# A change to a kernel

A Trainium2 kernel in Tile. Each change is traced through the code before it is run; then its result is given, and at the end why.

## The inputs

From the reference program:

~~~python
D_MODEL = 1024
BATCH = 1
SEQ = 2048
DEPTH = 1
DEC_BATCH = 8
DEC_SEQ = 1
PAST_LEN = 16384
PAGE_SIZE = 128
MIX_WIDTH = D_MODEL
MLSTM_WIDTH = MIX_WIDTH // 2
POOL_WIDTH = MIX_WIDTH - MLSTM_WIDTH
N_HEADS = 4
HEAD_DIM = MLSTM_WIDTH // N_HEADS
POOL_WINDOWS = (2, 4, 8, 16)
N_POOL_GROUPS = len(POOL_WINDOWS)
POOL_GROUP_DIM = POOL_WIDTH // N_POOL_GROUPS
POOL_BUF = max(POOL_WINDOWS) - 1
D_FF = 4 * D_MODEL
CHUNK = 64
EPS = 1e-6
IN_COLS = 4 * MLSTM_WIDTH + 2 * N_HEADS + POOL_WIDTH
kernel_name = "hymba_mlstm_pool_adaln_step"
_drawn_inputs = setup_inputs
def setup_inputs(seed: int = 0) -> dict:
    key = jax.random.key(seed)
    ks = jax.random.split(key, 24)
    nrm = jax.random.normal
    f32 = jnp.float32
    d = {}
    d['x_prompt'] = nrm(ks[0], (BATCH, SEQ, D_MODEL), f32)
    d['x_sample'] = nrm(ks[1], (DEC_BATCH, DEC_SEQ, D_MODEL), f32)
    d['c_prompt'] = nrm(ks[2], (BATCH, D_MODEL), f32)
    d['c_sample'] = nrm(ks[3], (DEC_BATCH, D_MODEL), f32)
    d['state_C'] = nrm(ks[4], (DEPTH, DEC_BATCH, N_HEADS, HEAD_DIM, HEAD_DIM), f32) * HEAD_DIM ** -0.5
    d['state_n'] = nrm(ks[5], (DEPTH, DEC_BATCH, N_HEADS, HEAD_DIM), f32) * 0.5
    d['state_m'] = nrm(ks[6], (DEPTH, DEC_BATCH, N_HEADS), f32)
    d['state_pool'] = nrm(ks[7], (DEPTH, DEC_BATCH, POOL_BUF, POOL_WIDTH), f32)
    d['w_ada'] = nrm(ks[8], (DEPTH, D_MODEL, 6 * D_MODEL), f32) * D_MODEL ** -0.5
    d['b_ada'] = nrm(ks[9], (DEPTH, 6 * D_MODEL), f32) * 0.02
    d['g_pre1'] = 1.0 + 0.05 * nrm(ks[10], (DEPTH, D_MODEL), f32)
    d['g_post1'] = 1.0 + 0.05 * nrm(ks[11], (DEPTH, D_MODEL), f32)
    d['w_in'] = nrm(ks[12], (DEPTH, D_MODEL, IN_COLS), f32) * D_MODEL ** -0.5
    d['b_ig'] = 0.1 * nrm(ks[13], (DEPTH, N_HEADS), f32)
    d['b_fg'] = jnp.linspace(3.0, 6.0, N_HEADS, dtype=f32)[None, :] + 0.1 * nrm(ks[14], (DEPTH, N_HEADS), f32)
    d['g_head'] = 1.0 + 0.05 * nrm(ks[15], (DEPTH, HEAD_DIM), f32)
    d['w_pool'] = nrm(ks[16], (DEPTH, N_POOL_GROUPS, POOL_GROUP_DIM, POOL_GROUP_DIM), f32) * POOL_GROUP_DIM ** -0.5
    d['pool_scale'] = 0.5 + 0.1 * nrm(ks[17], (DEPTH, POOL_WIDTH), f32)
    d['w_out'] = nrm(ks[18], (DEPTH, MIX_WIDTH, D_MODEL), f32) * MIX_WIDTH ** -0.5
    d['g_pre2'] = 1.0 + 0.05 * nrm(ks[19], (DEPTH, D_MODEL), f32)
    d['g_post2'] = 1.0 + 0.05 * nrm(ks[20], (DEPTH, D_MODEL), f32)
    d['w_up'] = nrm(ks[21], (DEPTH, D_MODEL, D_FF), f32) * D_MODEL ** -0.5
    d['w_down'] = nrm(ks[22], (DEPTH, D_FF, D_MODEL), f32) * D_FF ** -0.5
    return d
def setup_inputs(seed=0):
    import zlib
    import numpy as np
    out = dict(_drawn_inputs(seed))
    spreads = {}
    factors = {'g_head': 2.814}
    for name, (base, spread) in spreads.items():
        noise = np.random.default_rng([zlib.crc32(name.encode()), seed]).standard_normal(out[name].shape)
        drawn = base * np.exp(spread * noise) if base else spread * noise
        out[name] = __import__('jax').numpy.asarray(drawn.astype(out[name].dtype))
    for name, factor in factors.items():
        out[name] = (out[name] * factor).astype(out[name].dtype)
    return out
~~~

## The kernel

This version passes the check below. Parts that the changes do not touch are left out, as marked.

~~~python
from contextlib import ExitStack
import concourse.bass as bass
import concourse.tile as tile
from concourse import mybir
from concourse._compat import with_exitstack
F32 = mybir.dt.float32
F32R = mybir.dt.float32r
BF16 = mybir.dt.bfloat16
I32 = mybir.dt.int32
AF = mybir.ActivationFunctionType
ALU = mybir.AluOpType
AX = mybir.AxisListType
PSUM = bass.MemoryType.PSUM
DRAM = bass.MemoryType.DRAM
P = 128
D = 1024
KT = D // P
H = 4
HD = 128
WM = H * HD
NS = 8
T = 512
NCH = T // P
TS = T + NS
UC = 256
# ... lines 26 to 29 left out
WARM_UP = 10
LOADED = 3
DFF = 4 * D
# ... lines 33 to 36 left out
        self.engine, self.tc, self.pinned = engine, tc, pinned
# ... lines 38 to 53 left out
):
# ... lines 55 to 58 left out
    S = x_prompt.shape[1]
    NB = S // T
# ... lines 61 to 64 left out
    w_ada_v = w_ada[0].rearrange("(k p) n -> p k n", p=P)
    w_in_v = w_in[0].rearrange("(k p) n -> p k n", p=P)
    w_out_v = w_out[0].rearrange("(k p) n -> p k n", p=P)
    w_up_v = w_up[0].rearrange("(k p) n -> p k n", p=P)
    w_down_v = w_down[0].rearrange("(k p) n -> p k n", p=P)
    const = ctx.enter_context(tc.tile_pool(name="const", bufs=1))
    acts = ctx.enter_context(tc.tile_pool(name="acts", bufs=3))
    wts = ctx.enter_context(tc.tile_pool(name="wts", bufs=4))
    rows = ctx.enter_context(tc.tile_pool(name="rows", bufs=2))
    small = ctx.enter_context(tc.tile_pool(name="small", bufs=3))
    dram = ctx.enter_context(tc.tile_pool(name="dram", bufs=1, space=DRAM))
# ... lines 76 to 78 left out
    def mm_bank():
        return bank("mm", 3)
    def tr_bank():
        return bank("tr", 2)
    def ml_bank():
        return bank("ml", 3)
    ident = const.tile([P, P], F32, name="ident")
# ... lines 86 to 92 left out
    def split(dst_hi, dst_lo, src, hi_eng=None):
        if hi_eng is None or hi_eng is act:
            act.copy(out=dst_hi, in_=src)
        else:
            hi_eng.tensor_copy(out=dst_hi, in_=src)
        dve.tensor_tensor(out=dst_lo, in0=src, in1=dst_hi.bitcast(F32), op=ALU.subtract)
    def fetch_unit(view):
        nk, n = view.shape[1:]
        raw = wts.tile([P, KT, UC], F32, name="raw", bufs=2)
        rv = raw.rearrange("p a b -> p (a b)")[:, :nk * n].rearrange("p (a b) -> p a b", b=n)
        sync.dma_start(out=rv, in_=view)
        return rv
    def split_unit(rv, gates=False):
        nk, n = rv.shape[1:]
        pieces = []
        m = 2 * UC // n
        for i in range(nk // m):
            hi = wts.tile([P, 2, UC + 8], F32R, name="whi", bufs=6)
            lo = wts.tile([P, 2, UC + 8], F32R, name="wlo", bufs=6)
# ... lines 112 to 114 left out
            split(hv[:, :, :n], lv[:, :, :n], rv[:, m * i:m * i + m, :])
            if gates:
                pool.tensor_copy(out=hv[:, :, n:], in_=gate_w[0][:, m * i:m * i + m])
                pool.tensor_copy(out=lv[:, :, n:], in_=gate_w[1][:, m * i:m * i + m])
            pieces += [(hv[:, kk], lv[:, kk]) for kk in range(m)]
        return pieces
    V0, O0, G0, U0 = 2 * WM, 3 * WM, 4 * WM, 4 * WM + 2 * H
    SH1, SC1, GA1, SH2, SC2, GA2 = (range(i * D // UC, (i + 1) * D // UC) for i in range(6))
    cols2 = [*SH2, *SC2]
    n_later = max(NB - 1, 1)
# ... lines 125 to 148 stand in the diff
                    yield next(up)
                for j in range(D // UC):
                    if b == 0:
                        yield cut(w_down_v[:, c * KT:(c + 1) * KT], 0, j)
                    else:
                        k0, hf = c * KT + j % 2 * 4, j // 2
                        yield w_down_v[:, k0:k0 + 4, hf * 512:(hf + 1) * 512]
    units_ahead, fetched = weight_units(), []
    def prefetch():
        unit = next(units_ahead, None)
        if unit is not None:
            fetched.append(fetch_unit(unit))
    def next_unit(gates=False):
        unit = split_unit(fetched.pop(0), gates)
        prefetch()
        return unit
    steps = []
    def tick():
        while steps:
            try:
                next(steps[0])
                return
            except StopIteration:
                steps.pop(0)
# ... lines 173 to 175 left out
    def proj(jobs, unit, xh, xl, w_stationary, order=None, ticks=0):
        order = order or (range(KT),)
        k_first, k_last = order[0][0], order[-1][-1]
        def step(out, a, b, j, k):
# ... lines 180 to 182 left out
            mh = xh[k // 4][:, k % 4, a:b]
            ml = xl[k // 4][:, k % 4, a:b]
# ... lines 185 to 200 left out
        for _ in range(3):
# ... lines 202 to 208 left out
    NM = NS + 1
    QP = 32
    NR = 3 * QP + NM + 1
    sel = const.tile([NR, NM], F32, name="sel")
# ... lines 213 to 224 left out
    sh_c = const.tile([P, 2, KT, NM], F32, name="sh_c")
    sc_c = const.tile([P, 2, KT, NM], F32, name="sc_c")
# ... lines 227 to 230 left out
    pscale = vcol[:, 16:20]
    def mod(raw, rt):
        mp = mm_bank()[:, :UC]
        for k0 in range(0, KT, 4):
# ... lines 235 to 237 left out
        act.copy(out=rt[:NR - 1], in_=mp[:NR - 1])
    def mod_load(u):
        raw = fetched.pop(0)
        rt = small.tile([NR, UC], F32, name="rt", bufs=2)
# ... lines 242 to 244 left out
    def cols_out(part, c0, rt):
# ... lines 246 to 250 left out
        k0 = c0 % D // P
# ... lines 252 to 257 left out
    def mod_cols(part, u):
        raw, rt = mod_load(u)
        return lambda: mod(raw, rt), lambda: cols_out(part, u * UC, rt)
    ga_sd = dram.tile([2, NS, D], F32, name="ga_sd")
    def mod_rows(part, u, g_post, ga_b):
        raw, rt = mod_load(u)
        c0 = u * UC % D
# ... lines 265 to 274 left out
    extras, late = [], []
# ... lines 276 to 285 left out
    def load_rows(src, p):
        xt = rows.tile([P, D], F32, name="xt", bufs=3)
        sync.dma_start(out=xt[:p], in_=src)
        return xt
    def scale_rows(xt, p, pin=False):
        junk = rows.tile([P, D], BF16, name="junk", bufs=1)
        ssq = small.tile([P, 1], F32, name="ssq")
# ... lines 293 to 303 left out
    def prenorm_steps(part, tiles, sample, xh, xl):
# ... lines 305 to 308 left out
        if sample is not None:
            tp = tr_bank()
# ... lines 311 to 318 left out
        for half in range(2):
            if half:
                xts = ahead + [scale_rows(load_rows(tiles[3], P), P, part == 0)]
                yield
                yield
            for k2 in range(KT // 2):
                tp = tr_bank().rearrange("p (k t) -> p k t", k=2)
                for kk in range(2):
                    k = 2 * k2 + kk
                    for i, xt in enumerate(xts):
                        pe.transpose(tp[:, kk, i * P:(i + 1) * P], xt[:, k * P:(k + 1) * P], ident)
                for kk in range(2):
                    k = 2 * k2 + kk
                    yt = rows.tile([P, TS // 2], F32, name="yt", bufs=2)[:, :2 * P]
                    act.activation(out=yt, in_=tp[:, kk], func=AF.Identity,
                                   scale=sc_c[:, part, k, 0:1], bias=sh_c[:, part, k, 0:1])
                    a = half * 2 * P
                    split(xh[k // 4][:, k % 4, a:a + 2 * P], xl[k // 4][:, k % 4, a:a + 2 * P], yt, hi_eng=dve)
                if half == 0 and k2 == 1:
                    ahead.append(scale_rows(load_rows(tiles[2], P), P, part == 0))
                yield
    def post_norm(halves, tmp, p, res, ga, dst):
        xt = rows.tile([P, D], F32, name="xt", bufs=3)
        sync.dma_start(out=xt[:p], in_=res)
        junk = rows.tile([P, D], BF16, name="junk", bufs=1)
        sq = small.tile([P, 2], F32, name="sq2", bufs=5)
        hw = D // 2
        for i, src in enumerate(halves):
            act.activation(out=junk[:p, i * hw:(i + 1) * hw], in_=src, func=AF.Square, accum_out=sq[:p, i:i + 1])
        ssq = small.tile([P, 1], F32, name="ssq")
        dve.tensor_tensor(out=ssq[:p], in0=sq[:p, 0:1], in1=sq[:p, 1:2], op=ALU.add)
        r = rsqrt_mean(ssq[:p], D, p, 1)
        for i, src in enumerate(halves):
            sl = slice(i * hw, (i + 1) * hw)
# ... lines 353 to 359 stand in the diff
        ssq = small.tile([P, 1], F32, name="ssq")
        dve.tensor_reduce(out=ssq[:p], in_=sq[:p], op=ALU.add, axis=AX.X)
        r = rsqrt_mean(ssq[:p], D, p, 1)
# ... lines 363 to 369 stand in the diff
        return [x1_d[b * T + i * P:b * T + (i + 1) * P] for i in range(NCH)]
    def y_tiles(b):
        return [y_d[b * T + i * P:b * T + (i + 1) * P] for i in range(NCH)]
    def spans(b):
        return [(0, TS // 2), (TS // 2, TS)] if b == 0 else [(0, T)]
    with tc.tile_pool(name="start", bufs=1) as sp0:
        c_t = sp0.tile([NM, D], F32, name="c_t")
        e_t = sp0.tile([P, KT, NM], F32, name="e_t")
        sync.dma_start(out=c_t[0:1], in_=c_prompt)
        sync.dma_start(out=c_t[1:NM], in_=c_sample)
        first = [u for i in range(D // UC) for u in (i, D // UC + i)]
        raws = {}
        def load_first(us):
            for u in us:
                raws[u] = sp0.tile([P, KT, UC], F32, name="raw0", bufs=6)
                sync.dma_start(out=raws[u], in_=w_ada_v[:, :, u * UC:(u + 1) * UC])
        xrows = [rows.tile([P, D], F32, name="xt", bufs=3) for _ in range(3)]
        xrows += [sp0.tile([P, D], F32, name=n) for n in ("x3", "xs")]
# ... lines 388 to 394 stand in the diff
        sync.dma_start(out=vec_in[8:16], in_=g_pre2[0].rearrange("(k p) -> k p", p=P))
        sync.dma_start(out=vec_in[16:20], in_=pool_scale[0].rearrange("(k p) -> k p", p=P))
# ... lines 397 to 415 stand in the diff
        cv = cps[:, :KT * NM].rearrange("p (k n) -> p k n", n=NM)
        cT = scT[:, :, :NM]
        act.activation(out=e_t, in_=cv, func=AF.Tanh, scale=0.5)
        dve.scalar_tensor_tensor(out=e_t, in0=e_t, scalar=1.0, in1=cv, op0=ALU.add, op1=ALU.mult)
        dve.tensor_scalar(out=cT, in0=e_t, scalar1=0.5, scalar2=None, op0=ALU.mult)
        vps = tr_bank()
        pe.transpose(vps[:, 0:24], vec_in, ident[:24, :24])
# ... lines 423 to 425 left out
        def square_first(tiles):
            ssq = small.tile([P, H], F32, name="hq")
            pool.memset(ssq, 1.0)
            for n, i in enumerate(tiles):
                p = P if i < NCH else NS
                junk = rows.tile([P, D], BF16, name="junk", bufs=1)
                act.activation(out=junk[:p], in_=xrows[i][:p], func=AF.Square, accum_out=ssq[:p, n:n + 1])
            return ssq
        def scale_first(tiles, ssq):
            r = rsqrt_mean(ssq, D, P, H)
            for n, i in enumerate(tiles):
                p = P if i < NCH else NS
                dve.tensor_scalar(out=xrows[i][:p], in0=xrows[i][:p], scalar1=r[:p, n:n + 1], scalar2=None,
                                  op0=ALU.mult)
# ... lines 440 to 446 stand in the diff
                act.copy(out=xT[:, 4 * hf:4 * hf + 4, i * P:i * P + p], in_=tp)
        xh0 = [acts.tile([P, 4, TS], F32R, name="hi4") for _ in range(2)]
        xl0 = [acts.tile([P, 4, TS], F32R, name="lo4") for _ in range(2)]
        def modulate(k):
# ... lines 451 to 462 stand in the diff
                a, p = (t * P, P) if t < NCH else (T, NS)
                for k in (2 * i, 2 * i + 1):
                    (wh, wl), mh, ml = unit[k % 2], *(x[k // 4][:, k % 4, a:a + p] for x in (xh0, xl0))
                    for n, (l, r) in enumerate([(mh, wh), (mh, wl), (ml, wh)]):
                        pe.matmul(out, lhsT=l, rhs=r, start=k == n == 0 and t % 2 == 0,
                                  stop=k == KT - 1 and n == 2 and (t % 2 == 1 or t == NCH))
        pairs = [(first[i], first[i + 1]) for i in range(0, len(first), 2)]
        def rt_of(u):
            return bias[:, u * UC:(u + 1) * UC]
        def cols(i, which):
            u = pairs[i][which]
            cols_out(0, u * UC, rt_of(u))
        pinned.append(True)
        early, rest = range(2), range(2, NCH + 1)
        v = [v_pair(i) for i in range(len(pairs))]
# ... lines 478 to 516 stand in the diff
        prefetch()
        prefetch()
        x_cur = (xh0, xl0)
    with tc.tile_pool(name="p1c", bufs=1) as p1c, tc.tile_pool(name="p1", bufs=1) as p1:
        selh = p1c.tile([36, H, P], F32R, name="selh")
        selh_f = p1.tile([36, H, P], F32, name="kw", bufs=2)
        pool.memset(selh_f, 0.0)
        for off in (0, 32):
# ... lines 525 to 527 left out
        e127 = p1c.tile([P, P], F32, name="e127")
# ... lines 529 to 531 left out
        ones8 = p1c.tile([NS, P], F32, name="ones8")
        pool.memset(ones8, 1.0)
        zrow = p1c.tile([H, P], F32, name="zrow")
        pool.memset(zrow, 0.0)
        pool.memset(selh_f, 0.0)
        rhls, quads = [], []
        for i in range(2):
            rhl = p1c.tile([36, P], F32R, name=f"rhl{i}")
            dve.tensor_copy(out=rhl, in_=selh_f[:, 0])
            rhls.append(rhl)
# ... lines 542 to 549 stand in the diff
            dve.tensor_scalar(out=icnt[:, g], in0=icnt[:, g], scalar1=float(w), scalar2=None, op0=ALU.min)
        dve.reciprocal(out=icnt, in_=icnt)
        msel = p1c.tile([NS * BUF, H, NS], F32, name="msel")
        pool.memset(msel, 1.0)
        for g, w in enumerate(WINDOWS):
            pool.affine_select(out=msel[:, g], in_=msel[:, g], pattern=[[-BUF, NS]], base=-(BUF + 1 - w),
                               channel_multiplier=1, compare_op=ALU.is_ge, fill=0.0)
            pool.affine_select(out=msel[:, g], in_=msel[:, g], pattern=[[BUF, NS]], base=BUF - 1,
                               channel_multiplier=-1, compare_op=ALU.is_ge, fill=0.0)
        C = p1c.tile([P, H, HD + 1], F32, name="C")
        pool.memset(C, 0.0)
        m_init = p1c.tile([H, 1], F32, name="m_init")
        pool.memset(m_init, 0.0)
        ucar = p1c.tile([P, H, BUF], F32, name="ucar")
        pool.memset(ucar, 0.0)
        vt = p1c.tile([P, NCH, H, HD + 1], F32, name="vt")
        pool.memset(vt[:, :, :, HD:], 1.0)
        vs = p1c.tile([NS, H, HD + 1], F32, name="vs")
        pool.memset(vs[:, :, HD:], 1.0)
        gs = p1c.tile([NS, 2 * H], F32, name="gs")
        ga_b = [p1c.tile([P, 512], F32, name=f"ga1b{i}") for i in range(2)]
        def logsig(out, x, p, shape):
            e = small.tile([P] + shape, F32, name="lse")[:p]
            dve.scalar_tensor_tensor(out=e, in0=x, scalar=-1.0, in1=x, op0=ALU.mult, op1=ALU.max)
            act.activation(out=e, in_=e, func=AF.Exp, scale=-1.0)
            act.activation(out=e, in_=e, func=AF.Ln, bias=one_t[:p])
            dve.scalar_tensor_tensor(out=out, in0=x, scalar=0.0, in1=e, op0=ALU.min, op1=ALU.subtract)
        def head_out(num, em, p, hv, junk):
            nd = small.tile([P, H], F32, name="nd")[:p]
            den = num[:, :, HD]
# ... lines 580 to 588 left out
        def head_mix(hv, p, sig, mh, ml, a):
            tp = tr_bank()[:, :H * p].rearrange("p (h t) -> p h t", h=H)
# ... lines 591 to 597 left out
        def sample_heads(q, k, hvs):
            sm = p1.tile([NS, H], F32, name="s_m")
            sync.dma_start(out=sm, in_=state_m[0])
            lf = small.tile([NS, H], F32, name="s_lf")
# ... lines 602 to 604 left out
            dve.tensor_tensor(out=g, in0=lf, in1=sm, op=ALU.add)
# ... lines 606 to 609 left out
            dve.tensor_tensor(out=w, in0=ig, in1=m, op=ALU.subtract)
            act.activation(out=w, in_=w, func=AF.Exp)
            a = p1.tile([NS, H], F32, name="s_a")
            dve.tensor_tensor(out=a, in0=g, in1=m, op=ALU.subtract)
            act.activation(out=a, in_=a, func=AF.Exp)
            em = p1.tile([NS, H], F32, name="s_em")
            act.activation(out=em, in_=m, func=AF.Exp, scale=-1.0)
            amask = p1.tile([NS, NS, H], F32, name="s_am")
            dve.tensor_tensor(out=amask, in0=a[:, None, :].broadcast_to([NS, NS, H]),
                              in1=ident[:NS, :NS, None].broadcast_to([NS, NS, H]), op=ALU.mult)
            bp = ml_bank()
            pe.matmul(bp[:, :NS * H], lhsT=ones8, rhs=amask.rearrange("p a b -> p (a b)"), start=True, stop=True)
            ab = p1.tile([P, NS, H], F32, name="s_ab")
            act.copy(out=ab, in_=bp[:, :NS * H].rearrange("p (a b) -> p a b", b=H))
            prod = p1.tile([P, H, NS], F32, name="s_prod")
            dve.tensor_tensor(out=prod, in0=q[:, :, T:], in1=k[:, :, T:], op=ALU.mult)
            sp = ml_bank()
            for h in range(H):
                pe.matmul(sp[:NS, h:h + 1], lhsT=prod[:, h], rhs=one_t, start=True, stop=True)
            s = p1.tile([NS, H], F32, name="s_s")
            dve.tensor_tensor(out=s, in0=sp[:NS, :H], in1=w, op=ALU.mult)
# ... lines 631 to 639 stand in the diff
                dve.tensor_copy(out=qm[:, b, :, b], in_=q[:, :, T + b])
            nt = p1.tile([NS * H, HD], F32, name="s_nt")
            sync.dma_start(out=nt, in_=state_n[0].rearrange("b h d -> (b h) d"))
            npz = tr_bank()
            pe.transpose(npz[:, :NS * H], nt, ident[:NS * H, :NS * H])
            nT = p1.tile([P, NS, H], F32, name="s_nT")
            dve.tensor_copy(out=nT, in_=npz[:, :NS * H].rearrange("p (a b) -> p a b", b=H))
# ... lines 647 to 698 stand in the diff
            act.copy(out=nts, in_=np2[:NS * H, :HD])
            sync.dma_start(out=n_sample[0].rearrange("b h d -> (b h) d"), in_=nts)
            hv = num[:, :, :HD]
            head_out(num, em, NS, hv, p1.tile([P, H, HD], F32, name="kw", bufs=2)[:NS])
            hvs.append(hv)
# ... lines 704 to 709 stand in the diff
            def v_out(j, vp, i, p):
                dst = vt[:, i] if i < NCH else vs
                act.copy(out=dst[:, 2 * j:2 * j + 2, :HD], in_=vp[:, :UC].rearrange("p (h d) -> p h d", h=2))
                if j == 1:
                    dst = gz[:, i] if i < NCH else gs
                    dve.tensor_tensor(out=dst, in0=vp[:, UC:], in1=bgate[:p], op=ALU.add)
            todo = [(i, P, i * P) for i in range(NCH)] + ([(NCH, NS, T)] if b == 0 else [])
            for j in range(2):
                if j == 0 and b == 0:
                    for vp, (i, p, _) in zip(v_first, todo):
# ... lines 720 to 723 left out
                n = UC + 2 * H if j == 1 else UC
                for grp in (todo[:2], todo[2:]):
                    vps = [mm_bank()[:p, :n] for _, p, _ in grp]
                    proj([(vp, a, a + p, None) for vp, (_, p, a) in zip(vps, grp)], unit, xh, xl, False,
                         None if j else (LOW, HIGH))
                    for vp, (i, p, _) in zip(vps, grp):
                        v_out(j, vp, i, p)
                finish()
            logsig(gz[:, :, H:], gz[:, :, H:], P, [NCH, H])
            q = p1.tile([P, H, TS], F32, name="q")
            k = p1.tile([P, H, TS], F32, name="k")
            def chunk_gates(c, m_init):
                rhl, quad = rhls[c % 2], quads[c % 2]
                gp = tr_bank()
                pe.transpose(gp[:H, 0:P], gz[:, c, H:], ident)
                pe.transpose(gp[:H, P:2 * P], gz[:, c, :H], ident)
                lf = p1.tile([H, 2, P], F32, name="lf", bufs=1)
                act.copy(out=lf, in_=gp[:H, :2 * P].rearrange("p (a t) -> p a t", a=2))
# ... lines 742 to 768 left out
            def chunk_weights(c):
# ... lines 770 to 777 left out
                wp = ml_bank().rearrange("p (h t) -> p h t", h=H)
# ... lines 779 to 791 left out
                kp = tr_bank().rearrange("p (h t) -> p h t", h=H)
                for h in range(H):
                    pe.transpose(kp[:, h], k[:, h, t0:t1], ident)
                kw = p1.tile([P, H, HD], F32, name="kw", bufs=2)
# ... lines 796 to 803 left out
            def chunk_heads(c, w, ae):
                t0, t1 = c * P, (c + 1) * P
                num = p1.tile([P, H, HD + 1], F32, name="num", bufs=2)
# ... lines 807 to 812 left out
                for g in range(2):
                    qc = ml_bank()[:, :2 * (HD + 1)].rearrange("p (h e) -> p h e", h=2)
# ... lines 815 to 823 left out
            def chunk_state(c, kw, al):
                for g in range(2):
                    up = ml_bank()[:, :2 * (HD + 1)].rearrange("p (h e) -> p h e", h=2)
# ... lines 827 to 870 left out
            def u_or_o(dst, off, func, scale, j0=0, j1=2):
                for j in range(j0, j1):
                    unit = next_unit()
                    finish = start_extra()
                    for jj in range(2):
                        for s0, s1 in sps:
                            mp = mm_bank()[:, :s1 - s0]
                            proj([(mp, s0, s1, jj)], unit, xh, xl, True, None, 1 if b == 0 and dst is uext else 2)
                            act.activation(out=dst[:, 2 * j + jj, off + s0:off + s1], in_=mp, func=func, scale=scale)
                    finish()
            u_or_o(uext, BUF, AF.Copy, 1.0)
            mh = [None, p1.tile([P, 4, TS], F32R, name="q")]
            ml = [None, p1.tile([P, 4, TS], F32R, name="k")]
# ... lines 884 to 887 left out
            def pool_sums(g):
# ... lines 889 to 891 left out
                while width < win:
                    nxt = p1.tile([P, nw], F32, name="ps_a" if width in (1, 4) else "ps_b")
                    lo = 2 * width - 1
                    dve.tensor_tensor(out=nxt[:, lo:], in0=cur[:, lo:], in1=cur[:, lo - width:nw - width], op=ALU.add)
                    cur = nxt
                    width *= 2
                pd = p1.tile([P, TS], F32, name="pd", bufs=2)
                u_now = uext[:, g, BUF:nw]
                dve.scalar_tensor_tensor(out=pd[:, :T], in0=cur[:, BUF:], scalar=1.0 / win, in1=u_now,
                                         op0=ALU.mult, op1=ALU.subtract)
                if b == 0:
                    dve.tensor_tensor(out=pd[:, :16], in0=cur[:, BUF:BUF + 16], in1=icnt[:, g], op=ALU.mult)
                    dve.tensor_tensor(out=pd[:, :16], in0=pd[:, :16], in1=u_now[:, :16], op=ALU.subtract)
                    sp = tr_bank()
                    pe.matmul(sp[:, :NS], lhsT=spool[:, g], rhs=msel[:, g], start=True, stop=True)
                    us = uext[:, g, nw:]
                    dve.tensor_tensor(out=pd[:, T:], in0=sp[:, :NS], in1=us, op=ALU.add)
# ... lines 909 to 929 stand in the diff
                up = tr_bank()
                for g in range(H):
                    pe.transpose(up[:BUF, g * P:(g + 1) * P], uext[:, g, T:T + BUF], ident)
                ur = p1.tile([P, H, P], F32, name="mx", bufs=1).rearrange("p a b -> p (a b)")[:BUF]
                act.copy(out=ur, in_=up[:BUF])
                sync.dma_start(out=pool_prompt[0, 0], in_=ur)
            if b == 0:
                up = tr_bank()
                for g in range(H):
                    pe.transpose(up[:NS, g * P:(g + 1) * P], uext[:, g, BUF + T:], ident)
                ur = p1.tile([P, H, P], F32, name="mx", bufs=1).rearrange("p a b -> p (a b)")[:BUF]
                act.copy(out=ur[:NS], in_=up[:NS])
# ... lines 942 to 944 left out
            mh[0] = acts.tile([P, 4, TS], F32R, name="hi4")
            ml[0] = acts.tile([P, 4, TS], F32R, name="lo4")
            m_init = m_last[0]
            if b < NB - 1:
                x_cur = prenorm(0, x_tiles(b + 1), None)
            else:
                x_cur = prenorm(1, x1_tiles(0), x1_d[S:]) if NB > 1 else None
            tick()
            for c in range(NCH):
                head_mix(hvs[c], P, sig, mh[0], ml[0], c * P)
            if b == 0:
                head_mix(hv_s[0], NS, sig, mh[0], ml[0], T)
            res = []
            for n, w in (("sig", TS), ("uext", BUF + TS)):
                rt = p1.tile([P, H, w], F32, name=n).rearrange("p a b -> p (a b)")
                res += [[rt[:, i * 512:(i + 1) * 512] for i in (0, 1)], [rt[:, i * 512:(i + 1) * 512] for i in (2, 3)]]
            todo = [(i, P, i * P) for i in range(NCH)]
            if b == 0:
                todo.append((NCH, NS, T))
                res.append([p1.tile([P, H, HD], F32, name="hv", bufs=4).rearrange("p a b -> p (a b)")[:NS]
# ... lines 965 to 996 left out
        act.copy(out=nf, in_=np3[:H, :HD])
# ... lines 998 to 1001 left out
    with tc.tile_pool(name="p2c", bufs=1) as p2c, tc.tile_pool(name="p2", bufs=1) as p2:
# ... lines 1003 to 1016 left out
        def finish_t(acc):
            for i in range(NCH + 1):
                p, a = (P, i * P) if i < NCH else (NS, T)
                halves = []
                for hf in range(2):
                    tp = tr_bank()
# ... lines 1023 to 1033 left out
        def down_rows(b, c, fh, fl, acc):
            last = c == DFF // CHUNK_FF - 1
            if last:
                res = []
                if b == NB - 1:
                    for n in ("hi4", "lo4"):
                        xr = acts.tile([P, 4, TS], F32R, name=n).rearrange("p a b -> p (a b)").bitcast(F32)
                        res += [xr[:, :D], xr[:, D:2 * D]]
                    for i in range(NCH):
                        sync.dma_start(out=res[i], in_=x1_tiles(b)[i])
            sqs = [small.tile([P, 2], F32, name="sq2", bufs=5) for _ in range(NCH)] if last else None
            for hf in range(2):
                mps = [ml_bank() for _ in range(3)] + [mm_bank()]
                for kk in range(2):
                    k0 = c * KT + 4 * kk
                    unit = next_unit()
                    for i in range(NCH):
                        mp, t0, t1 = mps[i], i * P, (i + 1) * P
                        for k in range(4):
                            (wh, wl), fhk, flk = unit[k], fh[kk][:, k, t0:t1], fl[kk][:, k, t0:t1]
                            for n, (l, r) in enumerate([(fhk, wh), (fhk, wl), (flk, wh)]):
# ... lines 1055 to 1059 left out
                        dst = acc[2 * i + hf][:, :512]
                        if c == 0:
                            act.copy(out=dst, in_=mp)
                        else:
                            dve.tensor_tensor(out=dst, in0=mp, in1=dst, op=ALU.add)
                        if last:
                            junk = rows.tile([P, D], BF16, name="junk", bufs=1)
                            act.activation(out=junk[:, :512], in_=dst, func=AF.Square, accum_out=sqs[i][:, hf:hf + 1])
# ... lines 1068 to 1074 stand in the diff
            acc = [p2.tile([P, TS], F32, name=f"acc{j}") for j in range(KT)]
            for c in range(DFF // CHUNK_FF):
                fh, fl = [], []
                for g in range(2):
                    fp = acts if (2 * c + g) % 4 == 0 else p2
                    fh.append(fp.tile([P, 4, TS], F32R, name="hi4", bufs=3))
                    fl.append(fp.tile([P, 4, TS], F32R, name="lo4", bufs=3))
                    for j in range(2):
                        f0 = c * CHUNK_FF + g * 512 + j * UC
                        unit = next_unit()
                        finish = start_extra()
                        todo = [(s0, s1, jj) for jj in range(2) for s0, s1 in sps]
                        n = 2 if f0 == 0 else 1
                        for i in range(0, len(todo), n):
                            jobs = [(mm_bank()[:, :s1 - s0], s0, s1, jj) for s0, s1, jj in todo[i:i + n]]
                            proj(jobs, unit, xh, xl, True, (LOW, HIGH) if f0 == 0 else None)
                            for mp, s0, s1, jj in jobs:
                                if b == 0 and f0 == 0:
                                    rt = ft = rows.tile([P, TS // 2], F32, name="yt", bufs=2)[:, :s1 - s0]
                                else:
                                    rt, ft = (p2.tile([P, T], F32, name=n, bufs=2)[:, :s1 - s0]
                                              for n in ("relu", "fsq"))
                                act.activation(out=rt, in_=mp, func=AF.Relu)
                                dve.tensor_tensor(out=ft, in0=rt, in1=rt, op=ALU.mult)
                                split(fh[g][:, 2 * j + jj, s0:s1], fl[g][:, 2 * j + jj, s0:s1], ft)
                        finish()
                if c == DFF // CHUNK_FF - 1 and b < NB - 1:
# ... lines 1102 to 1117 left out
def kernel(**inputs):
# ... lines 1119 to 1125 left out
    for name in _INS:
        a = _np.ascontiguousarray(inputs[name])
        arrays[f"in_{name}_dram"] = a
        args.append(nc.dram_tensor(f"in_{name}_dram", a.shape, _mybir.dt.from_np(a.dtype), kind="ExternalInput").ap())
    outs = _outs(inputs["x_prompt"].shape[1])
    for i, (shape, dtype) in enumerate(outs):
        dt = _mybir.dt.from_np(_np.dtype(dtype))
        args.append(nc.dram_tensor(f"out_{i}_dram", shape, dt, kind="ExternalOutput").ap())
# ... lines 1134 to 1137 left out
~~~

## The check

Each version is built for the chip and then run in the instruction-level simulator with its race detector on. The run must end, and the outputs must be finite and agree with the reference within bounds. A version can fail by a data race, a semaphore race, a deadlock, NaN or inf, wrong values, a read of memory that it has not written, or a refusal by the build. The simulator fills memory that was never written with NaN and refuses most reads of bytes that still belong to an earlier tile. Tile gives a tile its slot at its first write; tiles of one tag take their slots in the order in which the code first writes them, while other ready work may be reordered; a deadlock over slots is found when the kernel is built.

## Change 1, to the kernel above

~~~diff
--- before.py
+++ after.py
@@ -125,24 +125,31 @@
     ada1 = [[*GA1]] + [[] for _ in range(NB - 1)]
     for b in range(n_later):
         ada1[min(b + 1, NB - 1)] += cols2[b * len(cols2) // n_later:(b + 1) * len(cols2) // n_later]
+    folded_d = dram.tile([WM, D], F32, name="folded_d")
+    folded_v = folded_d.rearrange("(k p) n -> p k n", p=P)
     def weight_units():
         def cut(view, c0, j=0):
             return view[:, :, c0 + j * UC:c0 + (j + 1) * UC]
-        def beside(units, ada):
-            ada = list(ada)
+        def ada(u):
+            return cut(w_ada_v, u * UC)
+        def w_out_half(half, hf):
+            return w_out_v[:, 4 * half:4 * half + 4, hf * 512:(hf + 1) * 512]
+        def beside(units, others):
+            others = list(others)
             for unit in units:
                 yield unit
-                if ada:
-                    yield cut(w_ada_v, ada.pop(0) * UC)
+                if others:
+                    yield others.pop(0)
         for b in range(NB):
             yield from beside(
                 [cut(w_in_v, V0, j) for j in range(b == 0, 2)]
-                + [cut(w_in_v, c0, j) for c0 in (0, WM, U0, O0) for j in range(2)], ada1[b])
+                + [cut(w_in_v, c0, j) for c0 in (0, WM, U0, O0) for j in range(2)],
+                [ada(u) for u in ada1[b]] + [w_out_half(1, hf) for hf in range(2) if b == 0])
             for hf in range(2):
-                for k0 in (4, 0):
-                    yield w_out_v[:, k0:k0 + 4, hf * 512:(hf + 1) * 512]
+                yield folded_v[:, :, hf * 512:(hf + 1) * 512]
+                yield w_out_half(0, hf)
         for b in range(NB):
-            up = beside([cut(w_up_v, 0, j) for j in range(DFF // UC)], GA2 if b == 0 else ())
+            up = beside([cut(w_up_v, 0, j) for j in range(DFF // UC)], [ada(u) for u in GA2] if b == 0 else ())
             n_up = CHUNK_FF // UC
             for c in range(DFF // CHUNK_FF):
                 for _ in range(n_up + (len(GA2) if b == 0 and c == 0 else 0)):
@@ -353,7 +360,7 @@
             dve.scalar_tensor_tensor(out=tmp[i], in0=src, scalar=r, in1=ga[i][:p], op0=ALU.mult, op1=ALU.mult)
             pool.tensor_tensor(out=xt[:p, sl], in0=xt[:p, sl], in1=tmp[i], op=ALU.add)
         sync.dma_start(out=dst, in_=xt[:p])
-    def finish_norm(scaled, sq, p, x_src, dst, xt=None):
+    def finish_norm(scaled, sq, p, x_src, dst, xt=None, by_half=False):
         if xt is None:
             xt = rows.tile([P, D], F32, name="xt", bufs=3)
             sync.dma_start(out=xt[:p], in_=x_src)
@@ -363,7 +370,10 @@
         for hf, src in enumerate(scaled):
             xv = xt[:p, hf * 512:(hf + 1) * 512]
             dve.scalar_tensor_tensor(out=xv, in0=src, scalar=r, in1=xv, op0=ALU.mult, op1=ALU.add)
-        sync.dma_start(out=dst, in_=xt[:p])
+            if by_half:
+                sync.dma_start(out=dst[:, hf * 512:(hf + 1) * 512], in_=xv)
+        if not by_half:
+            sync.dma_start(out=dst, in_=xt[:p])
     def x_tiles(b):
         return [x_d[b * T + i * P:b * T + (i + 1) * P] for i in range(NCH)]
     def x1_tiles(b):
@@ -388,7 +398,8 @@
         def load_x(i):
             sync.dma_start(out=xrows[i][:P if i < NCH else NS], in_=x_tiles(0)[i] if i < NCH else xs_d)
         gate_f = sp0.tile([P, KT, 2 * H], F32, name="gate_f")
-        load_first(first[:1])
+        for i in range(NCH + 1):
+            load_x(i)
         vec_in = sp0.tile([24, P], F32, name="vec_in")
         pool.memset(vec_in, 0.0)
         sync.dma_start(out=vec_in[0:8], in_=g_pre1[0].rearrange("(k p) -> k p", p=P))
@@ -397,19 +408,18 @@
         sync.dma_start(out=vec_in[20:21], in_=g_head)
         bias = sp0.tile([NR, 2 * D], F32, name="bias")
         sync.dma_start(out=bias[NR - 1:], in_=b_ada[:, :2 * D])
-        load_x(0)
-        load_x(1)
-        load_first(first[1:2])
+        load_first(first[:4])
+        v_raw = fetch_unit(w_in_v[:, :, V0:V0 + UC])
+        load_first(first[4:6])
         sync.dma_start(out=bgate[:, 0:H], in_=b_ig.broadcast_to([P, H]))
         sync.dma_start(out=bgate[:, H:], in_=b_fg.broadcast_to([P, H]))
-        sync.dma_start(out=gate_f, in_=w_in_v[:, :, G0:U0])
-        for i in range(2, NCH + 1):
-            load_x(i)
-        load_first(first[2:6])
-        v_raw = fetch_unit(w_in_v[:, :, V0:V0 + UC])
-        wp = ml_bank()
-        for _ in range(WARM_UP):
-            pe.matmul(wp[:, :P], lhsT=ident, rhs=ident, start=True, stop=True)
+        wp = mm_bank()
+        v_banks = [ml_bank() for _ in range(3)]
+        v_first = [v_banks[i // 2][:, i % 2 * UC:(i % 2 + 1) * UC] for i in range(NCH)] + [v_banks[2][:NS, :UC]]
+        def warm_up(n):
+            for _ in range(n):
+                pe.matmul(wp[:, :P], lhsT=ident, rhs=ident, start=True, stop=True)
+        warm_up(WARM_UP)
         cps = tr_bank()
         for k in range(KT):
             pe.transpose(cps[:, k * NM:(k + 1) * NM], c_t[:, k * P:(k + 1) * P], ident[:NM, :NM])
@@ -440,7 +450,7 @@
         def transpose_first(i):
             p = P if i < NCH else NS
             for hf in range(2):
-                tp = ml_bank()[:, :4 * p].rearrange("p (k t) -> p k t", k=4)
+                tp = tr_bank()[:, :4 * p].rearrange("p (k t) -> p k t", k=4)
                 for kk in range(4):
                     k = 4 * hf + kk
                     pe.transpose(tp[:, kk], xrows[i][:p, k * P:(k + 1) * P], ident[:p, :p])
@@ -451,12 +461,13 @@
             y = xT[:, k, :T]
             act.activation(out=y, in_=y, func=AF.Identity, scale=sc_c[:, 0, k, 0:1], bias=sh_c[:, 0, k, 0:1])
             y = xT[:, k, T:]
-            dve.tensor_tensor(out=y, in0=y, in1=sc_c[:, 0, k, 1:NM], op=ALU.mult)
-            dve.tensor_tensor(out=y, in0=y, in1=sh_c[:, 0, k, 1:NM], op=ALU.add)
+            pool.tensor_tensor(out=y, in0=y, in1=sc_c[:, 0, k, 1:NM], op=ALU.mult)
+            pool.tensor_tensor(out=y, in0=y, in1=sh_c[:, 0, k, 1:NM], op=ALU.add)
             split(xh0[k // 4][:, k % 4], xl0[k // 4][:, k % 4], xT[:, k], hi_eng=dve)
         def v_pair(i):
             modulate(2 * i)
             modulate(2 * i + 1)
+            yield
             unit = split_unit(v_raw[:, 2 * i:2 * i + 2])
             yield
             for t, out in enumerate(v_first):
@@ -478,39 +489,45 @@
         def mods(i, which):
             u = pairs[i][which]
             mod(raws[u], rt_of(u))
-        scale_first(early, square_first(early))
-        mods(0, 0)
+        ssq = square_first(early)
+        scale_first(early, ssq)
         ssq = square_first(rest)
-        transpose_first(0)
-        load_first(first[6:])
-        mods(0, 1)
-        transpose_first(1)
+        for t in early:
+            transpose_first(t)
         scale_first(rest, ssq)
-        cols(0, 0)
-        mods(1, 0)
-        cols(0, 1)
         for t in rest:
             transpose_first(t)
-        v_banks = [ml_bank() for _ in range(3)]
-        v_first = [v_banks[i // 2][:, i % 2 * UC:(i % 2 + 1) * UC] for i in range(NCH)] + [v_banks[2][:NS, :UC]]
+        def mod_pair(i):
+            for which in range(2):
+                mods(i, which)
+            for which in range(2):
+                cols(i, which)
+        mod_pair(0)
+        load_first(first[6:])
+        sync.dma_start(out=gate_f, in_=w_in_v[:, :, G0:U0])
+        next(v[0], None)
+        mods(1, 0)
         mods(1, 1)
         cols(1, 0)
-        next(v[0])
+        cols(1, 1)
+        next(v[0], None)
+        next(v[1], None)
         mods(2, 0)
-        cols(1, 1)
+        next(v[0], None)
+        next(v[1], None)
         mods(2, 1)
-        next(v[1])
         cols(2, 0)
-        next(v[0], None)
         cols(2, 1)
+        next(v[1], None)
+        next(v[2], None)
+        next(v[2], None)
         mods(3, 0)
-        next(v[2])
         mods(3, 1)
         cols(3, 0)
-        next(v[1], None)
         cols(3, 1)
-        next(v[3])
         next(v[2], None)
+        next(v[3], None)
+        next(v[3], None)
         next(v[3], None)
         pinned.clear()
         split(*gate_w, gate_f)
@@ -542,8 +559,25 @@
             quad = p1c.tile([68, P], F32, name=f"quad{i}")
             pool.memset(quad, 0.0)
             quads.append(quad)
-        wpl = p1c.tile([P, H, P], F32, name="wpl")
+        wpl = p1.tile([P, H, HD], F32, name="kw", bufs=2)
         sync.dma_start(out=wpl, in_=w_pool[0].rearrange("g c d -> c g d"))
+        wp_t = p1c.tile([P, H, P], F32, name="wp_t")
+        wp_ps = tr_bank().rearrange("p (g c) -> p g c", g=H)
+        for g in range(H):
+            pe.transpose(wp_ps[:, g], wpl[:, g], ident)
+        for g in range(H):
+            act.activation(out=wp_t[:, g], in_=wp_ps[:, g], func=AF.Copy, scale=pscale[:, g:g + 1])
+        def fold(hf):
+            raw = fetched.pop(0)
+            prefetch()
+            def product():
+                for g in range(H):
+                    fp = mm_bank()
+                    pe.matmul(fp, lhsT=wp_t[:, g], rhs=raw[:, g], start=True, stop=True)
+                    act.copy(out=raw[:, g], in_=fp)
+            def store():
+                sync.dma_start(out=folded_v[:, :, hf * 512:(hf + 1) * 512], in_=raw)
+            return product, store
         icnt = p1c.tile([P, H, 16], F32, name="icnt")
         pool.iota(icnt, pattern=[[0, H], [1, 16]], base=1, channel_multiplier=0, allow_small_or_imprecise_dtypes=True)
         for g, w in enumerate(WINDOWS):
@@ -631,9 +665,13 @@
             kp = tr_bank()
             for h in range(H):
                 pe.transpose(kp[:NS, h * HD:(h + 1) * HD], k[:, h, T:], ident)
+            quarters = [slice(h * QP, h * QP + NS) for h in range(H)]
             kw = p1.tile([P, H, HD], F32, name="kw", bufs=2)[:NS]
             dve.tensor_tensor(out=kw, in0=kp[:NS].rearrange("p (h d) -> p h d", h=H),
                               in1=w[:, :, None].broadcast_to([NS, H, HD]), op=ALU.mult)
+            aq = p1.tile([3 * QP + NS, 1], F32, name="s_aq")
+            for h, at in enumerate(quarters):
+                dve.tensor_copy(out=aq[at], in_=a[:, h:h + 1])
             qm = p1.tile([P, NS, H, NS], F32, name="s_qm")
             pool.memset(qm, 0.0)
             for b in range(NS):
@@ -647,52 +685,41 @@
             n1 = p1.tile([P, NS, H], F32, name="s_n1")
             num = p1.tile([P, H, HD + 1], F32, name="num", bufs=2)[:NS]
             yield
-            turns = [(g, b) for g in range(2) for b in range(NS)]
             room = [acts.tile([P, 4, TS], F32R, name=n) for n in ("hi4", "lo4")]
             slots = [t.rearrange("p a b -> p (a b)").bitcast(F32)[:, :16 * (HD + 1)]
                      .rearrange("p (s h e) -> p s h e", s=4, h=4)[:, i] for t in room for i in range(4)]
-            def load(i):
-                g, b = turns[2 * i]
-                for bb in range(2):
-                    sync.dma_start(out=slots[i][:, 2 * bb:2 * bb + 2, :HD],
-                                   in_=state_C[0, b + bb, 2 * g:2 * g + 2].rearrange("h d e -> d h e"))
-            for i in range(LOADED):
-                load(i)
-            def ready(g, b):
-                hs = slice(2 * g, 2 * g + 2)
-                n = turns.index((g, b))
-                if n % 2 == 0 and n // 2 + LOADED < len(slots):
-                    load(n // 2 + LOADED)
-                ct = slots[n // 2][:, 2 * (n % 2):2 * (n % 2) + 2]
-                dve.tensor_copy(out=ct[:, :, HD], in_=nT[:, b, hs])
-                km = small.tile([NR, UC], F32, name="rt", bufs=2)[:NS].rearrange("p (h d) -> p h d", h=2)
-                dve.tensor_scalar(out=km, in0=kw[:, hs], scalar1=ident[:NS, b:b + 1], scalar2=None, op0=ALU.mult)
-                return ct, km
-            coming = ready(*turns[0])
-            for g in range(2):
-                hs = slice(2 * g, 2 * g + 2)
-                qc = ml_bank()[:NS, :2 * (HD + 1)].rearrange("p (h e) -> p h e", h=2)
-                for b in range(NS):
-                    ct, km = coming
-                    if turns.index((g, b)) + 1 < len(turns):
-                        coming = ready(*turns[turns.index((g, b)) + 1])
-                    for h in range(2):
-                        pe.matmul(qc[:, h], lhsT=qm[:, b, 2 * g + h], rhs=ct[:, h],
-                                  start=b == 0 and h == 0, stop=b == NS - 1 and h == 1)
-                    up = ml_bank()[:, :2 * (HD + 1)].rearrange("p (h e) -> p h e", h=2)
-                    for h in range(2):
-                        pe.matmul(up[:, h], lhsT=km[:, h], rhs=vs[:, 2 * g + h], start=h == 0, stop=h == 1)
-                    for h in range(2):
-                        dve.scalar_tensor_tensor(out=ct[:, h], in0=ct[:, h], scalar=ab[:, b, 2 * g + h:2 * g + h + 1],
-                                                 in1=up[:, h], op0=ALU.mult, op1=ALU.add)
-                    sync.dma_start(out=C_sample[0, b, hs].rearrange("h d e -> d h e"), in_=ct[:, :, :HD])
-                    dve.tensor_copy(out=n1[:, b, hs], in_=ct[:, :, HD])
-                    yield
-                for hh in range(2):
-                    h = 2 * g + hh
-                    act.activation(out=num[:, h], in_=qc[:, hh], func=AF.Copy, scale=a[:, h:h + 1])
-                    dve.scalar_tensor_tensor(out=num[:, h], in0=vs[:, h], scalar=s[:, h:h + 1], in1=num[:, h],
-                                             op0=ALU.mult, op1=ALU.add)
+            def load(b):
+                sync.dma_start(out=slots[b][:, :, :HD], in_=state_C[0, b].rearrange("h d e -> d h e"))
+            for b in range(LOADED):
+                load(b)
+            def ready(b):
+                if b + LOADED < NS:
+                    load(b + LOADED)
+                dve.tensor_copy(out=slots[b][:, :, HD], in_=nT[:, b])
+                km = p1.tile([P, H, HD + 1], F32, name="w", bufs=2)[:NS, :, :HD]
+                dve.tensor_scalar(out=km, in0=kw, scalar1=ident[:NS, b:b + 1], scalar2=None, op0=ALU.mult)
+                return km
+            coming = ready(0)
+            qc = ml_bank()[:, :HD + 1]
+            for b in range(NS):
+                ct, km = slots[b], coming
+                if b + 1 < NS:
+                    coming = ready(b + 1)
+                for h, at in enumerate(quarters):
+                    pe.matmul(qc[at], lhsT=qm[:, b, h], rhs=ct[:, h], start=b == 0, stop=b == NS - 1)
+                ups = [ml_bank()[:, :2 * (HD + 1)].rearrange("p (g e) -> p g e", g=2) for _ in range(2)]
+                for h in range(H):
+                    pe.matmul(ups[h // 2][:, h % 2], lhsT=km[:, h], rhs=vs[:, h], start=h % 2 == 0, stop=h % 2 == 1)
+                for h in range(H):
+                    dve.scalar_tensor_tensor(out=ct[:, h], in0=ct[:, h], scalar=ab[:, b, h:h + 1],
+                                             in1=ups[h // 2][:, h % 2], op0=ALU.mult, op1=ALU.add)
+                sync.dma_start(out=C_sample[0, b].rearrange("h d e -> d h e"), in_=ct[:, :, :HD])
+                dve.tensor_copy(out=n1[:, b], in_=ct[:, :, HD])
+                yield
+            for h, at in enumerate(quarters):
+                act.activation(out=num[:, h], in_=qc[at], func=AF.Copy, scale=aq[at])
+                dve.scalar_tensor_tensor(out=num[:, h], in0=vs[:, h], scalar=s[:, h:h + 1], in1=num[:, h],
+                                         op0=ALU.mult, op1=ALU.add)
             np2 = tr_bank()
             pe.transpose(np2[:NS * H, :HD], n1.rearrange("p a b -> p (a b)"), ident)
             nts = p1.tile([NS * H, HD], F32, name="s_nt")
@@ -704,6 +731,8 @@
         for b in range(NB):
             extras += [(lambda u=u: mod_rows(0, u, g_post1, ga_b)) if u in GA1 else (lambda u=u: mod_cols(1, u))
                        for u in ada1[b]]
+            if b == 0:
+                extras += [lambda hf=hf: fold(hf) for hf in range(2)]
             xh, xl = x_cur
             sps = spans(b)
             gz = p1.tile([P, NCH, 2 * H], F32, name="gz")
@@ -909,21 +938,17 @@
                     dve.scalar_tensor_tensor(out=pd[:, T:], in0=pd[:, T:], scalar=1.0 / win, in1=us,
                                              op0=ALU.mult, op1=ALU.subtract)
                 return pd
-            def pool_map(g, pd):
-                for s0, s1 in sps:
-                    pp = ml_bank()[:, :s1 - s0]
-                    pe.matmul(pp, lhsT=wpl[:, g], rhs=pd[:, s0:s1], start=True, stop=True)
-                    act.activation(out=mh[1][:, g, s0:s1], in_=pp, func=AF.Copy, scale=pscale[:, g:g + 1])
-                    dve.scalar_tensor_tensor(out=ml[1][:, g, s0:s1], in0=pp, scalar=pscale[:, g:g + 1],
-                                             in1=mh[1][:, g, s0:s1].bitcast(F32), op0=ALU.mult, op1=ALU.subtract)
+            def pool_split(g, pd):
+                n = sps[-1][1]
+                split(mh[1][:, g, :n], ml[1][:, g, :n], pd[:, :n])
             pds = [pool_sums(g) for g in range(2)]
             u_or_o(sig, 0, AF.Tanh, 0.5, 0, 1)
             for g in range(2):
-                pool_map(g, pds[g])
+                pool_split(g, pds[g])
             pds += [pool_sums(g) for g in range(2, H)]
             u_or_o(sig, 0, AF.Tanh, 0.5, 1, 2)
             for g in range(2, H):
-                pool_map(g, pds[g])
+                pool_split(g, pds[g])
             if b < NB - 1:
                 dve.tensor_copy(out=ucar, in_=uext[:, :, T:T + BUF])
             else:
@@ -1068,7 +1093,8 @@
                             pool.tensor_tensor(out=dst, in0=dst, in1=ga_b[hf], op=ALU.mult)
                             if hf:
                                 finish_norm([acc[2 * i + h][:, :512] for h in range(2)], sqs[i], P, x1_tiles(b)[i],
-                                            y_tiles(b)[i], res[i] if res else None)
+                                            y_tiles(b)[i], res[i] if res else None,
+                                            b == NB - 1 and i == NCH - 1)
         for b in range(NB):
             xh, xl = x_cur
             sps = spans(b)
~~~

### Trace

1. Hunks in order.
- weight_units: new DRAM tile `folded_d` [512,1024]; the `w_out` rows 512:1024 halves ride beside the b == 0 units; `folded_v` replaces the k0 = 4 units. Tag "raw" (bufs=2).
- finish_norm: optional store by halves.
- Start loads reordered; `wp` moves to "mm"; `v_banks` take all three "ml" banks early.
- transpose_first: "ml" to "tr".
- modulate: sample columns move to `pool`; v_pair gains a yield.
- Start schedule rewritten; the `gate_f` load moves later.
- `wpl` joins tag "kw"; new `wp_t`, `wp_ps` ("tr"), `fold` ("mm").
- sample_heads: `quarters`, `aq`; the loop runs over b with four heads; one `qc` and two `ups` in "ml"; `km` joins tag "w".
- Extras gain `fold`; pool_map becomes pool_split; `by_half` on the last tile.

2. Are the b == 0 units consumed in the order they are yielded? NB = 4, `ada1[0]` = GA1, 4 units. The main list is `range(True, 2)`, one V unit, plus 8, so 9 units; `others` has 4 + 2 = 6. Sequence: V1, a0, Q0, a1, Q1, a2, K0, a3, K1, wo(1,0), U0, wo(1,1), U1, O0, O1, folded0, wo(0,0), folded1, wo(0,1). Extras are 4 mod_rows, then fold(0), fold(1). In `u_or_o` each `next_unit()` is followed by `start_extra()`. The V, Q and K call sites and start_extra itself are left out. With one extra per unit, fold(0) pops after K1 and gets wo(1,0); fold(1) pops after U0 and gets wo(1,1). Counts agree.

3. Is `folded_d` read before it is stored? Two fetches run ahead. Popping O0 leaves [O1] and prefetches folded0; popping O1 prefetches folded1. The pair `(product, store)` has the form of mod_cols' pair. fold(0) starts at K1 and fold(1) at U0, and `finish()` closes each unit, so both are traced before O0. Whether `store` runs at that `finish()` or is deferred through `late` lies in lines left out. A deferral of one unit puts store(1) at U1, still before O1's prefetch. `folded_d` is a pool tile, so its read after write is a tracked dependency. Blocks 1 to 3 only re-read it.

4. Does "raw" deadlock with two slots? fold pops wo(1,0) and prefetches two units ahead; that fetch waits for a free slot, and the slot of wo(1,0) frees after `store`. `store` needs product's four matmuls and ACT copies, none of which need the waiting fetch. mod_load pops the same way. No cycle is visible.

5. Fold arithmetic. `wpl[c,g,d]` is transposed to `wp_ps[d,g,c]` and scaled per partition d by `pscale[:, g]`. The matmul gives fp[c,n] = sum over d of wpl[c,d]·pscale[d]·w_out[512+128g+d, n]. `raw` is [128,4,512], and each fp is 512 fp32, one bank. `act.copy(out=raw[:, g])` follows the matmul that read `raw[:, g]`, through fp. pool_split then feeds the unmapped `pd` with n = 520 for b == 0 and 512 otherwise; `pd[:, T:]` is written only under `b == 0`, matching that width. The folded unit sits where k0 = 4 sat, with the same shape. All operands are F32 on both sides.

6. Tag "kw": `selh_f` takes slot one and is last read by `dve.tensor_copy(out=rhl, in_=selh_f[:, 0])`; `wpl` takes the other and is finished after four transposes, now that pool_map is gone. The next two "kw" tiles wait only on these early reads.

7. Start banks. `v_banks` get slots at their first write, in v_pair(0)'s matmuls. Before that, `wp` and `mod` use "mm", and transpose_first uses "tr" with two banks, each drained by `act.copy` to `xT`. The bank used by cols_out is left out. `pool.tensor_tensor` touches `xT`, `sc_c`, `sh_c`; `sc_c` and `sh_c` are SBUF constants, and `xT` is the destination of a PSUM evacuation, so no PSUM operand reaches GpSimd.

8. Generator counts: each v[i] needs three `next` calls (modulate, split, matmuls). v0: three, the first after `mod_pair(0)`. v1: first after `cols(1, 1)`, then two more. v2: first after `cols(2, 1)`, third after `cols(3, 1)`. v3: three at the end. Pair i writes columns k = 2i, 2i+1, so each modulate follows its writers. Matmul groups run in order v0, v1, v2, v3, so `start` at k = 0 comes first. Tags whi/wlo (bufs=6): at most two pieces are live. `load_first(first[6:])` takes the 7th and 8th "raw0" tiles after mods(0,0) and mods(0,1) have read theirs. `gate_f` is loaded before `split(*gate_w, gate_f)`.

9. `qc` accumulation. Four groups share one bank at partitions 0:8, 32:40, 64:72, 96:104, each with `start=b == 0`. The Trainium skill, "PSUM — Partial Sum Buffer", states that a first matmul clears bits only in the quadrants it writes and that groups in different quadrants of a bank are independent. So h = 1's start leaves h = 0's bits. Each has K = 128, so these are column tiles, not row tiles. The Trainium skill, "TensorE: Matmul & The Clock Gate", lists output starts 0, 32, 64 and 96 as tile positions, while warning of a quadrant 3 bug in one bus table; the legal list covers h = 3.

10. `ups`: `start=h % 2 == 0` clears the bank, h odd writes columns 129:258 with clear bits and overwrites. All 128 partitions, 258 columns, fully written before the DVE read.

11. Do the "ml" banks suffice? `qc` holds one bank for all eight trips; each trip takes two `ups`, which fills three. The earlier version peaked at two. At each `yield` both `ups` have all their readers traced, so interleaved "ml" users wait only for those DVE ops. A deadlock could come from an outside "ml" tile written before a trip and read after it in trace order. `v_first` is drained by v_out at j == 0; the yields in chunk_heads and around chunk_weights and chunk_state and the place where sample_heads is stepped are left out.

12. Tag "w" for `km`: km(0), then km(1) in trip 0, km(2) in trip 1 after km(0)'s matmuls. At each yield one km is live, and inside a trip two, the full bufs=2. The other users of "w" are in lines left out; a chunk tile of that tag live across these trips would leave `km` one slot. `kw` already lives across them under bufs=2 in the passing code, which hints at separate phases but does not settle it.

13. Slots: eight slots, one per b. Loads 0..2 first, ready(0..4) load 3..7. Column HD comes from `nT[:, b]` in ready(b), before trip b. `n1[:, b]` is filled for all b.

14. `aq`: DVE copies `a[:, h]` from partitions 0:8 to `aq[32h:32h+8]`, one input each. `scale=aq[at]` reads exactly these rows, at the partitions of `qc[at]`, with the output at partitions 0:8. The starts are quadrant aligned; on differing input and output starts for ScalarE the Trainium skill does not say.

15. `by_half` stores two disjoint column halves, each after its `scalar_tensor_tensor`. Space: `wpl` leaves p1c and `wp_t` of equal size enters.

16. No printed line yields a fault. Open risks in rank: a slot deadlock on "ml" or "w" (steps 11, 12), a refusal of the shifted operands (steps 9, 14), a misplaced `store` (step 3). The riskiest new access is the shared `qc` bank, closed by `quarters = [slice(h * QP, h * QP + NS) ...]`. The version is expected to pass.

Verdict before the run: it passes the check (chance of passing: 69 in 100).

### Result

The version passed the check.

## Why change 1 passed

A near version failed with a data race:

~~~text
PsumBankConflict: PSUM bank conflict (core 0): PE WRITE(ml_2442) and the earlier PE WRITE(ml_2442) both use PSUM bank 5, partitions 0-31, and nothing orders them: the earlier instruction is PE instruction #1285 and engine PE is only synchronized with PE instructions through #1249. PSUM collision: two Tensor Engine matmuls from different row tiles (stationary operands at SBUF partitions 0 and 64, tiling mode 32x128) write the same PSUM bank quadrant (partitions 0-127 and 0-127) without ordering. The PE array runs different row tiles of one tiling mode concurrently; on trn2 this is NRT error 1004 (PSUM_COLLISION) at 4 or more fp32 columns per matmul and silently wrong sums at 1-2 columns.
[cut]
~~~

From that version to this one:

~~~diff
--- before.py
+++ after.py
@@ -667,12 +667,9 @@
                 pe.transpose(kp[:NS, h * HD:(h + 1) * HD], k[:, h, T:], ident)
             quarters = [slice(h * QP, h * QP + NS) for h in range(H)]
-            kw = p1.tile([3 * QP + NS, HD], F32, name="s_kw")
-            pool.memset(kw, 0.0)
-            vq = p1.tile([3 * QP + NS, HD + 1], F32, name="s_vq")
+            kw = p1.tile([P, H, HD], F32, name="kw", bufs=2)[:NS]
+            dve.tensor_tensor(out=kw, in0=kp[:NS].rearrange("p (h d) -> p h d", h=H),
+                              in1=w[:, :, None].broadcast_to([NS, H, HD]), op=ALU.mult)
             aq = p1.tile([3 * QP + NS, 1], F32, name="s_aq")
             for h, at in enumerate(quarters):
-                dve.tensor_scalar(out=kw[at], in0=kp[:NS, h * HD:(h + 1) * HD], scalar1=w[:, h:h + 1], scalar2=None,
-                                  op0=ALU.mult)
-                dve.tensor_copy(out=vq[at], in_=vs[:, h])
                 dve.tensor_copy(out=aq[at], in_=a[:, h:h + 1])
             qm = p1.tile([P, NS, H, NS], F32, name="s_qm")
@@ -700,6 +697,6 @@
                     load(b + LOADED)
                 dve.tensor_copy(out=slots[b][:, :, HD], in_=nT[:, b])
-                km = small.tile([NR, UC], F32, name="rt", bufs=2)[:3 * QP + NS, :HD]
-                dve.tensor_scalar(out=km, in0=kw, scalar1=sel[:3 * QP + NS, b:b + 1], scalar2=None, op0=ALU.mult)
+                km = p1.tile([P, H, HD + 1], F32, name="w", bufs=2)[:NS, :, :HD]
+                dve.tensor_scalar(out=km, in0=kw, scalar1=ident[:NS, b:b + 1], scalar2=None, op0=ALU.mult)
                 return km
             coming = ready(0)
@@ -712,9 +709,9 @@
                     pe.matmul(qc[at], lhsT=qm[:, b, h], rhs=ct[:, h], start=b == 0, stop=b == NS - 1)
                 ups = [ml_bank()[:, :2 * (HD + 1)].rearrange("p (g e) -> p g e", g=2) for _ in range(2)]
-                for h, at in enumerate(quarters):
-                    pe.matmul(ups[h % 2][:, h // 2], lhsT=km[at], rhs=vq[at], start=h < 2, stop=h >= 2)
+                for h in range(H):
+                    pe.matmul(ups[h // 2][:, h % 2], lhsT=km[:, h], rhs=vs[:, h], start=h % 2 == 0, stop=h % 2 == 1)
                 for h in range(H):
                     dve.scalar_tensor_tensor(out=ct[:, h], in0=ct[:, h], scalar=ab[:, b, h:h + 1],
-                                             in1=ups[h % 2][:, h // 2], op0=ALU.mult, op1=ALU.add)
+                                             in1=ups[h // 2][:, h % 2], op0=ALU.mult, op1=ALU.add)
                 sync.dma_start(out=C_sample[0, b].rearrange("h d e -> d h e"), in_=ct[:, :, :HD])
                 dve.tensor_copy(out=n1[:, b], in_=ct[:, :, HD])
~~~

The tightest place is the per-sample state update in `sample_heads`, where two matmuls share each `ups` bank. The rule comes from the Trainium skill, "PSUM — Partial Sum Buffer", and the message agrees: without ordering, TensorE writes from different row tiles of one tiling mode into one bank and quadrant run concurrently and collide.

The near version stacked the four heads at partitions 0, 32, 64 and 96 and issued `pe.matmul(ups[h % 2][:, h // 2], lhsT=km[at], rhs=vq[at], ...)`. With 8 contraction rows, each head became its own row tile. `ups[0]` received heads 0 and 2, whose stationary operands start at 0 and 64, the pair of partitions that the message names, and both wrote all 128 output partitions. Program order on TensorE does not separate such writes, so on trn2 this harms a run: 129 columns per matmul is in the error 1004 range. `ups[1]` has the same shape of fault at 32 and 96 (not run).

This version keeps the heads along the free dimension: `lhsT=km[:, h], rhs=vs[:, h]`, both on partitions 0:8. All four matmuls use one row tile, so queue order suffices, as it did for `up` in the earlier kernel. `start=h % 2 == 0` clears each bank once. The shared `qc` bank holds because `lhsT=qm[:, b, h]` spans 128 partitions and the outputs lie in four quadrants.

The trace in hindsight. Step 9 decided the `qc` bank correctly: full-height operands, outputs in four quadrants. Step 3 has one false count: popping O1 prefetches `w_out_half(0, 0)`, and the second `folded_v` half is prefetched one pop later, when the first is popped; that leaves `store` more room, so the step's conclusion stands. Step 10 checked flags and columns of `ups` but never asked where `km[:, h]` and `vs[:, h]` start, which is the check the near version failed; step 16 ranked `qc` as riskiest instead. Steps 2, 3, 7, 11 and 12 rested on left-out lines. The pass settles, for build and simulator, the "ml" and "w" slot doubts, the timing of `store`, and acceptance of `qc[at]` and `aq[at]` at shifted partitions.

To carry over. When a change packs several matmuls with a short contraction into one PSUM bank, check the start partition of each `lhsT` and `rhs`: different starts are different row tiles, which in one tiling mode must not write the same bank and quadrant without ordering.
